# A change to a kernel

A Trainium2 kernel in raw Bass. Each change is traced through the code before it is run; then its result is given, and at the end why.

## The inputs

From the reference program:

~~~python
D_MODEL = 1024
BATCH = 1
SEQ = 512
DEPTH = 1
DEC_BATCH = 8
DEC_SEQ = 1
PAST_LEN = 4096
PAGE_SIZE = 128
N_META = 16
RET_HEADS = 4
RET_DK = 128
RET_DV = 256
RET_CHUNK = 128
MLA_HEADS = 8
Q_LORA = 384
KV_LORA = 256
NOPE_DIM = 64
ROPE_DIM = 32
QK_DIM = NOPE_DIM + ROPE_DIM
V_DIM = 64
ATTN_BLOCK = 128
D_FF = 4 * D_MODEL
ROPE_BASE = 10000.0
EPS = 1e-6
RET_QK_W = RET_HEADS * RET_DK
RET_V_W = RET_HEADS * RET_DV
MLA_V_W = MLA_HEADS * V_DIM
SPLITS = (RET_QK_W, RET_QK_W, RET_V_W, RET_V_W, Q_LORA, KV_LORA, ROPE_DIM, D_MODEL, D_MODEL)
IN_W = sum(SPLITS)
kernel_name = "retnet_mla_gated_hybrid_step"
_drawn_inputs = setup_inputs
def setup_inputs(seed: int = 0) -> dict:
    key = jax.random.key(seed)
    ks = jax.random.split(key, 22)
    n_pages = PAST_LEN // PAGE_SIZE
    used = DEC_BATCH * n_pages
    n_pool = used + max(1, used // 4)
    f32 = jnp.float32
    nrm = lambda k, shape, s: jax.random.normal(k, shape, f32) * s
    gain = lambda k, shape: 1.0 + 0.02 * jax.random.normal(k, shape, f32)
    page_table = jax.random.permutation(ks[5], n_pool)[:used].reshape(DEC_BATCH, n_pages).astype(jnp.int32)
    return {
        'x_prompt': nrm(ks[0], (BATCH, SEQ, D_MODEL), 1.0),
        'x_sample': nrm(ks[1], (DEC_BATCH, DEC_SEQ, D_MODEL), 1.0),
        'cache_ckv': nrm(ks[2], (DEPTH, n_pool, PAGE_SIZE, KV_LORA), 1.0),
        'cache_krope': nrm(ks[3], (DEPTH, n_pool, PAGE_SIZE, ROPE_DIM), 1.0),
        'state_ret': nrm(ks[4], (DEPTH, DEC_BATCH, RET_HEADS, RET_DK, RET_DV), 0.3),
        'page_table': page_table,
        'meta_tokens': nrm(ks[6], (N_META, D_MODEL), 1.0),
        'norm_mix': gain(ks[7], (DEPTH, D_MODEL)),
        'w_in': nrm(ks[8], (DEPTH, D_MODEL, IN_W), D_MODEL ** -0.5),
        'g_qa': gain(ks[9], (DEPTH, Q_LORA)),
        'w_qb': nrm(ks[10], (DEPTH, Q_LORA, MLA_HEADS * QK_DIM), Q_LORA ** -0.5),
        'g_kva': gain(ks[11], (DEPTH, KV_LORA)),
        'w_uk': nrm(ks[12], (DEPTH, KV_LORA, MLA_HEADS, NOPE_DIM), KV_LORA ** -0.5),
        'w_uv': nrm(ks[13], (DEPTH, KV_LORA, MLA_HEADS, V_DIM), KV_LORA ** -0.5),
        'g_qn': gain(ks[14], (DEPTH, QK_DIM)),
        'g_kn': gain(ks[15], (DEPTH, QK_DIM)),
        'w_ret_o': nrm(ks[16], (DEPTH, RET_V_W, D_MODEL), RET_V_W ** -0.5),
        'w_mla_o': nrm(ks[17], (DEPTH, MLA_V_W, D_MODEL), MLA_V_W ** -0.5),
        'w_out': nrm(ks[18], (DEPTH, D_MODEL, D_MODEL), D_MODEL ** -0.5),
        'norm_ffn': gain(ks[19], (DEPTH, D_MODEL)),
        'w_up': nrm(ks[20], (DEPTH, D_MODEL, D_FF), D_MODEL ** -0.5),
        'w_down': nrm(ks[21], (DEPTH, D_FF, D_MODEL), D_FF ** -0.5),
    }
def setup_inputs(seed=0):
    import zlib
    import numpy as np
    out = dict(_drawn_inputs(seed))
    spreads = {}
    factors = {'cache_ckv': 3.962,
     'cache_krope': 7.271,
     'g_qa': 8.0,
     'g_kva': 2.81,
     'g_qn': 8.0,
     'g_kn': 8.0,
     'norm_ffn': 3.236}
    for name, (base, spread) in spreads.items():
        noise = np.random.default_rng([zlib.crc32(name.encode()), seed]).standard_normal(out[name].shape)
        drawn = base * np.exp(spread * noise) if base else spread * noise
        out[name] = __import__('jax').numpy.asarray(drawn.astype(out[name].dtype))
    for name, factor in factors.items():
        out[name] = (out[name] * factor).astype(out[name].dtype)
    return out
~~~

## The kernel

This version passes the check below. Parts that the changes do not touch are left out, as marked.

~~~python
import numpy as np
import concourse.bass as bass
from concourse import mybir
F32 = mybir.dt.float32
F32R = mybir.dt.float32r
I32 = mybir.dt.int32
BF16 = mybir.dt.bfloat16
ALU = mybir.AluOpType
ACT = mybir.ActivationFunctionType
AX = mybir.AxisListType
P = 128
D = 1024
KD = D // P
N_META, SEQ = 16, 512
NPROMPT = N_META + SEQ
# ... lines 16 to 24 left out
MH, QL, KVL, ND, RD, VD = 8, 384, 256, 64, 32, 64
QK = ND + RD
# ... lines 27 to 34 left out
    at, out = 0, {}
# ... lines 36 to 48 left out
        self.nc, self.at = nc, at
# ... lines 50 to 59 left out
def rsqrt(dve, y, t, tmp, chain, at, done):
    dve.tensor_scalar(y.bitcast(I32), t.bitcast(I32), -0.5, float(0x5F3759DF), ALU.mult, ALU.add).then_inc(chain, 1)
    for n in range(3):
# ... lines 63 to 67 left out
        dve.scalar_tensor_tensor(y, tmp, 1.5, y, ALU.add, ALU.mult).then_inc(chain if n < 2 else done, 1)
def rsqrt_step(dve, i, y, t, tmp, chain, at, done):
    if i == 0:
        dve.tensor_scalar(y.bitcast(I32), t.bitcast(I32), -0.5, float(0x5F3759DF), ALU.mult, ALU.add).then_inc(chain, 1)
# ... lines 72 to 77 left out
    else:
        dve.scalar_tensor_tensor(y, tmp, 1.5, y, ALU.add, ALU.mult).then_inc(done if i == 9 else chain, 1)
def project_tokens(nc, m, ps, ring, att):
# ... lines 81 to 110 left out
    sums, means, inv = ([p(f"{x}{n}", [P, NT, MH]) for n in range(2)] for x in ("qk_sums", "qk_means", "qk_inv"))
# ... lines 112 to 125 left out
    refq, warm, inv_done, rope_step, rope_done, k_roped, stored = (
        sem("p1_" + s) for s in ("rsqrtq", "warm", "inv_done", "rope_step", "rope_done", "k_roped", "stored"))
# ... lines 128 to 131 left out
    turned = ps[1][:].rearrange("p b n -> p (b n)")[:, 0:5 * P].rearrange("p (k n) -> p k n", k=5)
    rx_ps = ps[2][:].rearrange("p b n -> p (b n)")
    def sync(sp):
# ... lines 135 to 150 left out
        for src, dp, ds in ((m.ctok, m.o_ckv_p, m.o_ckv_s), (m.krtok, m.o_kr_p, m.o_kr_s)):
            sp.dma_start(dp[0:4 * P, :].rearrange("(t p) r -> p t r", p=P), src[:, 0:4, :]).then_inc(stored, 16)
            sp.dma_start(dp[4 * P:NPROMPT, :], src[0:TAIL, 4, :]).then_inc(stored, 16)
# ... lines 154 to 160 left out
    def scalar(act):
        def z_evac(t):
            n, d = TILES[t][1], z_ps[t]
            act.wait_ge(z_done, t + 1)
            nc.scalar.activation(z1[0:n, t, 0:QL], d[0:n, 0, 0:QL], ACT.Copy, scale=rtok[0:n, t:t + 1]).then_inc(z_out, 1)
            nc.scalar.activation(z1[0:n, t, QL:W1N], d[0:n, 1, 0:W1N - QL], ACT.Copy, scale=rtok[0:n, t:t + 1]).then_inc(z_out, 1)
# ... lines 167 to 171 left out
        def turned_hi(t):
            t0, n = TILES[t]
            act.wait_ge(tr_done, t + 1)
            nc.scalar.activation(qch[:, :, t0:t0 + n], turned[:, :, 0:n], ACT.Copy).then_inc(qc_hi, 1)
        def small_hi(j):
            dst, src = ((wqh, wqr), (ukh, ukr), (uvh, uvr))[j]
            act.wait_ge(small_in[j], 16)
            nc.scalar.activation(dst[:], src[:], ACT.Copy).then_inc(sm_hi, 1)
        def q_evac(t):
            n, d = TILES[t][1], ps[3 - t % 2]
            act.wait_ge(q_done, t + 1)
            nc.scalar.activation(m.q[0:n, t, :].rearrange("p (b n) -> p b n", b=2), d[0:n, :, 0:MH * QK // 2], ACT.Copy).then_inc(q_out, 1)
# ... lines 184 to 186 left out
        def kv_evac(t):
# ... lines 188 to 190 left out
            nc.scalar.activation(m.k[0:n, t, :, 0:ND], heads, ACT.Copy).then_inc(kv_out, 1)
            nc.scalar.activation(m.v[0:n, t, :], d[0:n, 1, :], ACT.Copy).then_inc(kv_out, 1)
# ... lines 193 to 195 left out
        nc.scalar.activation(krm[:], krs[:], ACT.Copy).then_inc(warm, 1)
        act.wait_ge(gmix_in, 16)
        for k in range(KD):
            act.wait_ge(x_in[k], 16)
            nc.scalar.activation(m.xh[:, k, :], xr[:, k, :], ACT.Copy, scale=c("gmix")[:, k:k + 1]).then_inc(x_hi, 1)
            act.wait_ge(w1_in[k], 16)
            nc.scalar.activation(w1h[:, k, :], w1r[:, k, :], ACT.Copy).then_inc(w1_hi, 1)
# ... lines 203 to 215 left out
        for t in range(NT):
            n = TILES[t][1]
            nc.scalar.activation(diag[0:n, t, 0:n], c("ident")[0:n, 0:n], ACT.Copy, scale=rtok[0:n, t:t + 1]).then_inc(diag_set, 1)
# ... lines 219 to 221 left out
        nc.scalar.activation(m.rx[:], rx_ps[:, 0:T], ACT.Copy).then_inc(rx_set, 1)
# ... lines 223 to 240 left out
    def gpsimd(pool):
        pool.wait_ge(consts_in, 32)
        cs, sn = c("cos"), c("sin")
        for t, (t0, n) in enumerate(TILES):
# ... lines 245 to 252 left out
            nc.gpsimd.tensor_tensor(m.krtok[0:n, t, 16:32], rt[0:n, 2, 0, :], rt[0:n, 3, 0, :], ALU.add).then_inc(kr_done, 1)
# ... lines 254 to 258 left out
        for t, (t0, n) in enumerate(TILES):
# ... lines 260 to 270 left out
            nc.gpsimd.tensor_tensor(b, rt[0:n, 2], rt[0:n, 3], ALU.add).then_inc(rope_done, 1)
    def vector(dve):
# ... lines 273 to 276 left out
        for k in range(KD):
# ... lines 278 to 282 left out
            if k:
                dve.wait_ge(x_sq, k + 1)
                wait(dve, x_sum, k - 1)
                dve.tensor_tensor(xsum[:], xsum[:], xsq[:, k % 2, :], ALU.add).then_inc(x_sum, 1)
# ... lines 287 to 289 left out
        dve.tensor_scalar(t_tok[:, 0:4], ps[3][:, 0, 0:4], 1.0 / D, EPS, ALU.mult, ALU.add).then_inc(rms_in, 1)
        dve.tensor_scalar(t_tok[0:n4, 4:5], ps[3][0:n4, 0, 4:5], 1.0 / D, EPS, ALU.mult, ALU.add).then_inc(rms_in, 1)
# ... lines 292 to 298 left out
        def inverse_rms(i):
            a, b = GROUPS[i]
            for t in range(a, b):
                n = TILES[t][1]
                dve.wait_ge(ss_done, 2 * t + 2)
                dve.tensor_scalar(uu[0:n, t, 0:1], ss[0:n, t, 0:1], 1.0 / QL, EPS, ALU.mult, ALU.add).then_inc(t1_ready, 1)
                dve.tensor_scalar(uu[0:n, t, 1:2], ss[0:n, t, 1:2], 1.0 / KVL, EPS, ALU.mult, ALU.add).then_inc(t1_ready, 1)
# ... lines 306 to 317 left out
        def turned_lo(t):
            t0, n = TILES[t]
            dve.wait_ge(qc_hi, t + 1)
            dve.tensor_tensor(qcl[:, :, t0:t0 + n], turned[:, :, 0:n], qch[:, :, t0:t0 + n].bitcast(F32), ALU.subtract).then_inc(qc_lo, 1)
        def reduce(x, t):
            n, u = TILES[t][1], NT * x + t
            dve.wait_ge(sq_done, u + 1)
            dve.tensor_reduce(sums[x][0:n, t], sq[0:n, u % 2, :, 0:ND] if x else sq[0:n, u % 2], AX.X, ALU.add).then_inc(red_done, 1)
        def inverse(x, part):
# ... lines 327 to 329 left out
            if x:
                dve.wait_ge(krm_done, 1)
                dve.scalar_tensor_tensor(means[x][:, a:b], sums[x][:, a:b], 1.0 / QK, krm[:, a:b].unsqueeze(2).to_broadcast([P, b - a, MH]),
                                         ALU.mult, ALU.add).then_inc(mean_done, 1)
            else:
                dve.tensor_scalar(means[x][:, a:b], sums[x][:, a:b], 1.0 / QK, EPS, ALU.mult, ALU.add).then_inc(mean_done, 1)
            dve.wait_ge(mean_done, i + 1)
            rsqrt(dve, inv[x][:, a:b], means[x][:, a:b], sums[x][:, a:b], refq, RSQRT_STEPS * i, inv_done)
            dve.wait_ge(inv_done, i + 1)
# ... lines 339 to 362 left out
        dve.tensor_scalar(krm[:], krs[:], 1.0 / QK, EPS, ALU.mult, ALU.add).then_inc(krm_done, 1)
# ... lines 364 to 376 left out
    def tensor(pe):
# ... lines 378 to 385 left out
        def turn(t):
# ... lines 387 to 390 left out
            for j in range(5):
                src = qan[t % 2][0:n, j * P:(j + 1) * P] if j < 3 else m.ctok[0:n, t, (j - 3) * P:(j - 2) * P]
                mm = nc.tensor.transpose(turned[:, j, 0:n], src, c("ident")[0:n, 0:n])
# ... lines 394 to 421 left out
        for t, (t0, n) in enumerate(TILES):
            mm = nc.tensor.matmul(ps[3][0:n, 0, t:t + 1], xsum[:, t0:t0 + n], c("ones")[:, 0:1], start=True, stop=True, skip_group_check=True)
# ... lines 424 to 435 left out
        for t, (t0, n) in enumerate(TILES):
            mm = nc.tensor.matmul(rx_ps[:, t0:t0 + n], c("ones")[0:n, :], diag[0:n, t, 0:n], start=True, stop=True, skip_group_check=True)
# ... lines 438 to 464 left out
NQ = SEQ // P
STEPS = MH * (NQ + 2)
# ... lines 467 to 472 left out
class PromptAttention:
    def __init__(self, nc, m, ps, ring, z_out):
        self.nc, self.m, self.ps, self.ring, self.d_z = nc, m, ps, ring, z_out
        sem = nc.alloc_semaphore
        p = Plan(nc, m.b0)
        self.probs, self.probs_t = ([p(f"{x}{n}", shape) for n in range(2)] for x, shape in (("probs", [P, NPROMPT]), ("probs_t", [P, NQ, P])))
        self.identb, self.maskb = p("ident_b", [P, P], BF16), p("mask_b", [P, P], BF16)
        self.short, self.short_t, self.short_v = p("short_probs", [P, NQ, MH, N_META]), p("short_probs_t", [P, NQ, P]), p("short_values", [P, NQ, MH * VD])
        self.gq = p("gq", [P, 1])
        self.neg, self.total, self.inv = (p(x, [P, 4]) for x in ("neg_max", "total", "inv_total"))
# ... lines 483 to 497 stand in the diff
    def step(self, i):
        if not 0 <= i < STEPS:
            return None, None
        h, x = divmod(i, NQ + 2)
        return h, x - 2
    def normalize(self, dve, h):
        n, m = TILES[4][1], self.m
        for of, inv in zip((m.q[:].rearrange("p t (h d) -> p t h d", h=MH), m.k[:]), m.qk_inv):
# ... lines 506 to 511 stand in the diff
        ring = self.ring
        wait(sp, ring.lo_done, g - 1)
        sp.dma_start(ring.raw[g % 2][:], self.m.d_wmain[retention_tile(g)]).then_inc(ring.loaded[g % 2], 16)
    def store(self, sp, g):
        sp.wait_ge(self.half_out, 2 * g + 2)
        sp.dma_start(self.d_z[:, g, :], self.staged[:, g % 4, :]).then_inc(self.stored[g % 4], 16)
    def split_hi(self, act, g):
# ... lines 519 to 521 left out
        self.nc.scalar.activation(ring.hi[s][:], ring.raw[s][:], ACT.Copy).then_inc(ring.hi_done, 1)
# ... lines 523 to 526 left out
    def evacuate(self, dve, half):
# ... lines 528 to 531 left out
        else:
            dve.wait_ge(self.half_done, g + 1)
            if g >= 4:
                dve.wait_ge(self.stored[g % 4], 16 * (g // 4))
        at = slice(b * HT, (b + 1) * HT)
        self.nc.vector.tensor_tensor(self.staged[:, g % 4, at], self.ps[3][:, b, 0:HT], m.rx[:, at], ALU.mult).then_inc(self.half_out, 1)
    def eighth(self, pe, n):
# ... lines 539 to 542 left out
        if quarter == 0:
            pe.wait_ge(ring.lo_done, g + 1)
            wait(pe, self.half_out, half - 1)
# ... lines 546 to 549 left out
        if quarter == 3:
            mm.then_inc(ring.product if b else self.half_done, 1)
# ... lines 552 to 568 left out
    def tensor(self, pe):
        nc, m, ps, flat = self.nc, self.m, self.ps, self.flat
        ident = m.const("ident")
        def buffer_free(i):
            h, t = self.step(i - 2)
            if h is None:
# ... lines 575 to 579 left out
            else:
                pe.wait_ge(self.exp_done, NQ * h + t + 1)
        def queries(i, h):
            pe.wait_ge(self.normed, 4 * h + 2)
            for t, (t0, n) in enumerate(TILES):
                mm = nc.tensor.transpose(flat[i % 2][0:QK, t0:t0 + n], m.q[0:n, t, QK * h:QK * (h + 1)], ident[0:n, 0:n])
            mm.then_inc(self.tq, 1)
        def keys(i, h):
            pe.wait_ge(self.normed, 4 * h + 4)
            for t, (t0, n) in enumerate(TILES):
                mm = nc.tensor.transpose(flat[i % 2][0:QK, t0:t0 + n], m.k[0:n, t, h, :], ident[0:n, 0:n])
            mm.then_inc(self.tk, 1)
        def scores(i, h, t):
            to, q, k = flat[i % 2], self.qts[h % 2][0:QK, N_META + t * P:N_META + (t + 1) * P], self.kts[h % 2]
            own, end = N_META + t * P, N_META + (t + 1) * P
# ... lines 595 to 597 left out
            pe.wait_ge(self.mask_set, 2)
            for a, e in ((0, min(end, BANK)), (BANK, end)):
                if a < e:
                    nc.tensor.matmul(to[:, a:e], q, k[0:QK, a:e], start=True, stop=False)
                    a = max(a, own)
                    mm = nc.tensor.matmul(to[:, a:e], self.identb[:], self.maskb[:, a - own:e - own], start=False, stop=True)
# ... lines 604 to 620 stand in the diff
            h, t = self.step(i)
            if h is not None:
                buffer_free(i)
                if t == -2:
                    queries(i, h)
                elif t == -1:
                    keys(i, h)
                else:
                    scores(i, h, t)
# ... lines 630 to 636 stand in the diff
            h, t = self.step(i - LAG_TURN)
            if h is not None and t >= 0:
                turn(h, t)
        pe.wait_ge(self.exp_done, NQ * MH)
        pe.wait_ge(self.short_done, NQ * MH)
        for t in range(NQ):
            mm = nc.tensor.transpose(ps[0][:, 0, t * P:(t + 1) * P], self.short[:, t].rearrange("p h n -> p (h n)"), ident)
        mm.then_inc(self.short_turned, 1)
    def short_place(self, t):
        return (self.ps[0][:, 1, :], self.ps[1][:, 0, :], self.ps[1][:, 1, :], self.ps[2][:, 0, :])[t]
    def short_values(self, pe):
# ... lines 648 to 679 stand in the diff
            act.wait_ge(self.tq, h + 1)
            act.wait_ge(self.gq_done, 1)
            nc.scalar.activation(self.qts[h % 2][0:QK, :], flat[i % 2][0:QK, 0:T], ACT.Copy, scale=self.gq[0:QK, :]).then_inc(self.q_ready, 1)
            act.wait_ge(self.q_ready, h + 1)
            nc.scalar.activation(m.q_new[0:QK, h, :], self.qts[h % 2][0:QK, NPROMPT:T], ACT.Copy).then_inc(self.q_new, 1)
        def exp(i, h, t):
            u, end = NQ * h + t, N_META + (t + 1) * P
            act.wait_ge(self.max_done, u + 1)
            wait(act, self.pt_done, u - 1)
            wait(act, self.short_done, u - 1)
            wait(act, self.inv_done, u - 3)
            nc.scalar.activation(self.probs[u % 2][:, 0:end], flat[i % 2][:, 0:end], ACT.Exp, bias=self.neg[:, u % 4:u % 4 + 1],
                                 accum_out=self.total[:, u % 4:u % 4 + 1]).then_inc(self.exp_done, 1)
# ... lines 693 to 700 stand in the diff
                queries(i, h)
            if i == 0:
                nc.scalar.activation(self.identb[:], m.const("ident"), ACT.Copy).then_inc(self.mask_set, 1)
                nc.scalar.activation(self.maskb[:], m.const("mask"), ACT.Copy).then_inc(self.mask_set, 1)
# ... lines 705 to 707 left out
            if h is not None and t >= 0:
                exp(i, h, t)
            h, t = self.step(i - LAG_TURN)
            if h is not None and t >= 0:
                take_turned(h, t)
    def vector(self, dve):
        nc, m, ps, flat = self.nc, self.m, self.ps, self.flat
        dve.scalar_tensor_tensor(self.gq[0:QK, :], m.const("gqn")[0:QK, :], QK ** -0.5, m.const("gkn")[0:QK, :], ALU.mult, ALU.mult).then_inc(self.gq_done, 1)
        def keys(i, h):
# ... lines 717 to 719 left out
            dve.tensor_copy(m.k_new[0:QK, h, :], self.kts[h % 2][0:QK, NPROMPT:T]).then_inc(self.q_new, 1)
        def maximum(i, h, t):
            u, end = NQ * h + t, N_META + (t + 1) * P
            dve.wait_ge(self.s_done, u + 1)
            wait(dve, self.exp_done, u - 3)
            dve.tensor_reduce(self.neg[:, u % 4:u % 4 + 1], flat[i % 2][:, 0:end], AX.X, ALU.max, negate=True).then_inc(self.max_done, 1)
# ... lines 726 to 741 stand in the diff
            h, t = self.step(i)
            if i == 1:
                keys(i, h)
            for half in self.halves_between(eighths_after(i - 2), eighths_after(i - 1)):
# ... lines 746 to 751 left out
            elif h is not None and t >= 0:
                maximum(i, h, t)
            h, t = self.step(i - 1)
            if h is not None and t >= 0:
                invert(h, t)
# ... lines 757 to 763 stand in the diff
WQN = 4 * ND + 4
def decode_attention(nc, m, ps, ring, att, rest):
    sem = nc.alloc_semaphore
    p = Plan(nc, m.b0)
# ... lines 768 to 790 left out
    uvr = Plan(nc, m.b0 + 4 * (16 + 13) * T)("uv_raw2", [P, 2, MH * VD])
# ... lines 792 to 809 left out
    (st_step, st_turned, st_head, st_spread, sm_done, p_done, pv_done, crow_done, acc_out, lsel_done, fin_done, rl_done,
     lat_done, o_done, o_out) = (sem("p3_" + x) for x in (
         "st_step", "st_turned", "st_head", "st_spread", "sm_done", "p_done", "pv_done", "crow_done", "acc_out",
         "lsel_done", "fin_done", "rl_done", "lat_done", "o_done", "o_out"))
    c = m.const
# ... lines 815 to 820 left out
    with nc.Block(no_gpsimd_drain=True) as block:
        @block.sync
        def _(sp):
# ... lines 824 to 841 left out
            def sequence(b, x2):
                for g in range(NGR):
                    pages = table_row(NGR * b + g)
                    keys(NGR * b + g, g % 2, pages)
                    if g == 0:
                        sp.wait_ge(cv_in, 16 * NPG * b)
                        sp.wait_ge(pv_done, 1 * b)
                        new_row(b, x2)
                    values(x2, g, pages)
            for g in range(2):
                keys(g, g % 2, table_row(g), first=True)
            att.load_short(sp)
            att.sync(sp)
            sp.wait_ge(att.pv_out, NQ * MH)
            for g in range(2):
                values(0, g, table_row(g))
            for g in range(14, 16):
                att.store(sp, g)
            rest.fetch(sp, 0)
            rest.fetch(sp, 1)
            sp.wait_ge(crow_set, 1)
            new_row(0, 0)
            for g in range(2, NGR):
# ... lines 865 to 871 stand in the diff
                for x2 in (1, 0):
                    sequence(2 * twice + 2 - x2, x2)
            sequence(NB - 1, 1)
            sp.wait_ge(kr_sq, NB * NGR)
# ... lines 876 to 879 left out
            sp.wait_ge(pv_done, NB)
            sp.dma_start(uvr[:], m.d_uv).then_inc(uv_in, 16)
            def close(slot):
                if slot == 7:
                    sp.wait_ge(pv_done, NB + 1)
# ... lines 885 to 889 left out
        def _(pool):
# ... lines 891 to 909 left out
            nc.gpsimd.memset(att.short_v[:], 0.0).then_inc(att.short_set, 1)
# ... lines 911 to 917 left out
        def _(act):
            att.scalar(act)
            att.take_short(act)
            att.tail_scalar(act, 0)
            act.wait_ge(set_in, 48)
# ... lines 923 to 934 stand in the diff
                if not isinstance(b, int) or b >= 2:
                    act.wait_ge(k_done, NPG * (b - 1))
                for dst, src in ((wqh, qah), (wql, qal)):
                    for f in range(2):
                        nc.scalar.activation(of_sequence(dst, b)[:, :, f, 4 * ND:WQN], src[:, :, 4 * f:4 * f + 4, bass.ds(b, 1)].rearrange("p r h o -> p r (h o)")
                                             .bitcast(F32), ACT.Copy).then_inc(wq_done, 1)
            def hi(n, half, j, first=False):
# ... lines 942 to 944 left out
                nc.scalar.activation(cth[:, j, :], ct[:, half, j, 0:KVL], ACT.Copy).then_inc(ct_hi, 1)
            def square(n, half, j, first=False):
# ... lines 947 to 951 left out
                nc.scalar.activation(sn[:, half, j], d[:, :, 4 * ND:WQN], ACT.Copy).then_inc(k_free, 1)
            def exp(b):
                act.wait_ge(sm_done, b + 1)
                act.wait_ge(pv_done, b + 1)
                nc.scalar.activation(pall[:, :, 0:MH], s_less[:, 0:NPG, :], ACT.Exp).then_inc(p_done, 1)
                nc.scalar.activation(pself[0:1, 0:MH], s_less[0:1, NPG, :], ACT.Exp).then_inc(crow_done, 1)
            def take_acc(b):
                act.wait_ge(pv_done, b + 2)
                nc.scalar.activation(accs[:], acc_ps[:, 0:KVL + 1], ACT.Copy).then_inc(acc_out, 1)
            def group(b, g, half, closes=False, first=False, final=False):
                n = NGR * b + g
                for j in range(GP):
# ... lines 964 to 969 left out
                    if j == 2:
# ... lines 971 to 973 left out
                        nc.scalar.activation(kt[:], turn_ps, ACT.Copy).then_inc(kt_done, 1)
# ... lines 975 to 1005 left out
        def _(dve):
# ... lines 1007 to 1016 left out
            dve.wait_ge(att.q_new, 2 * MH)
            for j in range(GP):
                dve.tensor_copy(qrope[RD * j:RD * j + RD, :, j, :], m.q_new[ND:QK].rearrange("p h b -> p b h")).then_inc(rope_set, 1)
            dve.tensor_tensor(prod[0:QK], m.q_new[0:QK].rearrange("p h b -> p b h"), m.k_new[0:QK].rearrange("p h b -> p b h"),
# ... lines 1021 to 1040 left out
            def sums(n, g, j):
                dve.wait_ge(sq_done, 4 * n + j + 1)
                to = ssq[:, GP * g + j, :] if isinstance(g, int) else ssq[:, bass.ds(GP * g + j, 1), :].rearrange("p o h -> p (o h)")
                dve.tensor_reduce(to, k2[:, j].rearrange("p b h d -> p (b h) d"), AX.X, ALU.add).then_inc(red_done, 1)
            def gather(n, g, half, b):
                four = slice(GP * g, GP * g + GP) if isinstance(g, int) else bass.ds(GP * g, GP)
                dve.wait_ge(kr_sq, n + 1)
                dve.tensor_reduce(kr4[:, four], kr2[:], AX.X, ALU.add).then_inc(kred, 1)
                dve.wait_ge(k_free, 4 * n + 4)
                dve.wait_ge(rope_done, n + 1)
                dve.tensor_tensor(sraw[:, bass.ds(b % 2, 1), four, :].rearrange("p o g h -> p (o g) h"), sn[:, half].rearrange("p g b h -> p g (b h)"),
                                  rope_ps[half].rearrange("p (g h) -> p g h", g=GP), ALU.add).then_inc(rope_free, 1)
            def norms(b):
                dve.wait_ge(kred, NGR * (b + 1))
                dve.tensor_scalar(kr4[:], kr4[:], 1.0 / QK, EPS, ALU.mult, ALU.add).then_inc(norm, 1)
                dve.wait_ge(norm, CH * b + 1)
                dve.wait_ge(red_done, NPG * (b + 1))
                dve.scalar_tensor_tensor(t3[:], ssq[:], 1.0 / QK, kr4[:].unsqueeze(2).to_broadcast([P, NPG, MH]), ALU.mult, ALU.add).then_inc(norm, 1)
# ... lines 1059 to 1071 left out
            def max_of_heads(b):
# ... lines 1073 to 1075 left out
                dve.tensor_scalar(mdiag[:], c("ident")[0:MH, 0:MH], mcol[:], None, ALU.mult).then_inc(st_head, 1)
# ... lines 1077 to 1106 left out
                        l_parts(b - 1)
                    if closes and (g, j) == (5, 3):
                        latent(b - 1)
                gather(n, g, half, b)
# ... lines 1111 to 1117 stand in the diff
            for b in range(1, NB - 1):
                for g in range(NGR):
                    group(b, g, g % 2, closes=True)
# ... lines 1121 to 1145 left out
            def output():
                dve.wait_ge(o_done, 1)
                dve.tensor_copy(m.ot[:, :, NPROMPT:T], acc_ps[:, 0:MH // 2 * NB].rearrange("p (k b) -> p k b", b=NB)).then_inc(o_out, 1)
            rest.vector(dve, close)
        @block.tensor
        def _(pe):
# ... lines 1152 to 1155 left out
            pe.wait_ge(att.q_new, 2 * MH)
            for r in range(2):
                for h in range(MH):
                    mm = nc.tensor.matmul(ab_ps[:, (r * MH + h) * NB:(r * MH + h + 1) * NB], ukt[0:ND, h, r * P:(r + 1) * P],
# ... lines 1160 to 1174 stand in the diff
                pe.wait_ge(ct_lo, 4 * n + j + 1)
                if not first or j >= 2:
                    pe.wait_ge(k_free, 4 * n + j - 1)
                for f in range(2):
# ... lines 1179 to 1183 left out
            def turn_rope(n, half, first=False):
# ... lines 1185 to 1187 left out
                nc.tensor.transpose(turn_ps, krc[:].rearrange("p g r -> p (g r)"), c("ident")).then_inc(kr_turned, 1)
            def rope(n, b, half, early=False):
                pe.wait_ge(kt_done, n + 1)
                if early:
                    pe.wait_ge(att.half_out, 32)
# ... lines 1193 to 1196 left out
            def values(b, x2, turn):
# ... lines 1198 to 1200 left out
                for g in range(NGR):
                    for j in range(GP):
                        nc.tensor.matmul(acc_ps[32 * j:32 * j + 32, 0:KVL + 1], pall[:, GP * g + j, :], cv[x2][:, GP * g + j, :],
                                         start=(g == 0), stop=False, skip_group_check=True)
# ... lines 1205 to 1207 left out
                nc.tensor.matmul(acc_ps[0:32, 0:KVL + 1], pself[:], crow[:, x2, :], start=False, stop=False, skip_group_check=True).then_inc(pv_done, 1)
            def turn_max(b):
                pe.wait_ge(st_step, 2 * b + 2)
                nc.tensor.transpose(st_ps[0:MH, 0:P], mx[:], c("ident")).then_inc(st_turned, 1)
# ... lines 1212 to 1214 left out
            def finish(b):
                pe.wait_ge(lsel_done, b + 1)
                for r in range(2):
                    nc.tensor.matmul(fin_ps[:, r * MH:(r + 1) * MH], accs[:, r * P:(r + 1) * P], c("sel"), start=True, stop=True,
                                     skip_group_check=True)
                nc.tensor.matmul(fin_ps[:, 2 * MH:3 * MH], c("ones"), lsel[:], start=True, stop=True,
                                 skip_group_check=True).then_inc(fin_done, 1)
# ... lines 1222 to 1264 left out
            def output():
                pe.wait_ge(lat_done, NB + 1)
                pe.wait_ge(uv_in, 16)
                for h in range(MH):
                    for r in range(2):
                        mm = nc.tensor.matmul(acc_ps[64 * (h % 2):64 * (h % 2) + VD, (h // 2) * NB:(h // 2 + 1) * NB],
                                              uvr[:, r, h * VD:(h + 1) * VD], lat[:, r, :, h], start=(r == 0), stop=(r == 1),
                                              skip_group_check=True)
# ... lines 1273 to 1288 left out
def wait(engine, semaphore, value):
    if not isinstance(value, int) or value > 0:
        engine.wait_ge(semaphore, value)
# ... lines 1292 to 1300 left out
class Chain:
    def __init__(self, nc, ps, ring, stages, sp_end=None, ahead=False, lead=1, then=None):
        self.nc, self.ps, self.ring, self.stages, self.sp_end, self.ahead, self.lead, self.then = nc, ps, ring, stages, sp_end, ahead, lead, then
# ... lines 1304 to 1307 left out
        for stage, after in zip(self.stages, self.stages[1:] + [self.then]):
# ... lines 1309 to 1317 left out
    def hi(self, act, stage, i, s):
# ... lines 1319 to 1321 left out
        self.nc.scalar.activation(ring.hi[s][:, 0:nk, :], ring.raw[s][:, 0:nk, :], ACT.Copy).then_inc(ring.hi_done, 1)
# ... lines 1323 to 1333 left out
    def sync(self, sp, more=None):
# ... lines 1335 to 1338 left out
        for stage, after in self.each():
            if stage.sp_start:
                stage.sp_start(sp)
            lead = self.lead if stage is self.stages[0] else 1
            for i in range(1, lead):
                for s in range(2):
                    self.fetch(sp, stage, i, s, ring.base + 2 * i + s)
                    if more and stage is self.stages[0]:
# ... lines 1347 to 1357 left out
    def scalar(self, act, more=None):
        def pair(stage, i, later):
            for s in range(2):
# ... lines 1361 to 1364 left out
                if more and stage is self.stages[0] and isinstance(i, int) and i < self.lead:
# ... lines 1366 to 1369 left out
        for stage, after in self.each():
            if stage.act_start:
                stage.act_start(act)
            lead = self.lead if stage is self.stages[0] else 1
# ... lines 1374 to 1390 left out
        for stage, after in self.each():
# ... lines 1392 to 1399 left out
    def tensor(self, pe, before=None, more=None):
        nc, ring, ps = self.nc, self.ring, self.ps
        def pair(stage, i, before=None):
# ... lines 1403 to 1420 left out
        for stage, after in self.each():
# ... lines 1422 to 1430 left out
        for stage, after in self.each():
# ... lines 1432 to 1446 left out
class GatedRetention:
    def __init__(self, nc, m, ps, ring, z_in, v_new, after):
        self.nc, self.m, self.ps, self.ring, self.d_z, self.d_v, self.after = nc, m, ps, ring, z_in, v_new, after
# ... lines 1450 to 1466 left out
        (self.rot_in, self.sw_in, self.rot_t, self.rotated, self.tok_turned, self.qd_done, self.tok_out, self.sc_done, self.sm_done,
         self.u_done, self.s_done, self.o_done, self.o_out, self.sq_done, self.sd_in, self.masks, self.grown, self.snew,
         self.refine, self.y_done, self.on_done, self.back, self.xr_done, self.xr_hi, self.xr_lo, self.st_out, self.sn_out,
         self.ss_set, self.eps_done, self.half_done, self.half_out, self.sig_done, self.silu_done, self.gate_done, self.z_in, self.v_out, self.vb_in, self.quad_done, self.quad_out) = (sem("ret_" + x) for x in (
# ... lines 1471 to 1541 left out
    def tensor(self, pe, close, half_free, keys_free):
        nc, m, ps, ring, rows, starts = self.nc, self.m, self.ps, self.ring, self.rows, self.starts
        kr, qr, ident = self.kr, self.qr, m.const("ident")
        NO = NT + 1
        def gate(slot, quarter):
            g, b = divmod(slot, 2)
            s = g % 2
            if quarter == 0:
# ... lines 1550 to 1552 left out
                wait(pe, self.half_out, slot - 1)
# ... lines 1554 to 1557 left out
            if quarter == 3:
                mm.then_inc(ring.product if b else self.half_done, 1)
# ... lines 1560 to 1578 left out
        def scores(h, t):
            n, t0 = rows[t], starts[t]
            to = self.score_place(t)
# ... lines 1582 to 1589 left out
            nc.tensor.matmul(to[0:n, 0:n], kr[:, t0:t0 + n], qr[:, t0:t0 + n], start=True, stop=True,
                             skip_group_check=True).then_inc(self.sc_done, 1)
            pe.wait_ge(self.tok_out, self.copies * h + 2 * t + 2)
            nc.tensor.matmul(to[:, P:P + DV], self.kd[0:n, t, :], self.vt[0:n, t, :], start=True, stop=True,
                             skip_group_check=True).then_inc(self.u_done, 1)
# ... lines 1595 to 1607 left out
        def new_outputs(h):
# ... lines 1609 to 1611 left out
            for b in range(NB):
                at = 32 * (b % 4)
                mm = nc.tensor.matmul(ps[2][at:at + 32, NT % 2, 0:DV], self.qm[:, b, :], self.sd[:, b, :], start=(b < 4), stop=(b >= 4),
                                      skip_group_check=True)
            mm.then_inc(self.quad_done, 1)
        def sum_quarters(h):
            pe.wait_ge(self.quad_out, h + 1)
            nc.tensor.matmul(ps[2][0:NB, NT % 2, 0:DV], m.const("sel"), self.quads[:], start=True, stop=True).then_inc(self.o_done, 1)
# ... lines 1620 to 1657 left out
    def split_hi(self, act, g):
# ... lines 1659 to 1664 left out
        self.nc.scalar.activation(ring.hi[s][:], ring.raw[s][:], ACT.Copy).then_inc(ring.hi_done, 1)
# ... lines 1666 to 1672 left out
    def scalar(self, act, close):
        nc, m, ps, ring, rows = self.nc, self.m, self.ps, self.ring, self.rows
        NO = NT + 1
        def sigmoid(g):
            act.wait_ge(self.half_out, 2 * g + 2)
# ... lines 1678 to 1683 left out
        def tokens(h, t):
            n = rows[t]
            act.wait_ge(self.tok_turned, NO * h + t + 1)
            if t < NT:
                decay = 2 * h + (t == NT - 1)
                nc.scalar.activation(self.kd[0:n, t, :], ps[0][0:n, t % 2, 0:P], ACT.Copy,
                                     scale=m.const("kdecay")[0:n, decay:decay + 1]).then_inc(self.tok_out, 1)
                nc.scalar.activation(self.vt[0:n, t, :], ps[0][0:n, t % 2, P:3 * P], ACT.Copy).then_inc(self.tok_out, 1)
            else:
                wait(act, self.v_out, 16 * h)
                nc.scalar.activation(self.vdt[:], ps[0][0:NB, t % 2, P:3 * P], ACT.Copy).then_inc(self.tok_out, 1)
        def grow(h):
            act.wait_ge(self.sd_in, 16 * h + 16)
            nc.scalar.activation(self.sd[:], self.sd[:], ACT.Copy, scale=m.const("gamma")[:, 3 * h + 2:3 * h + 3]).then_inc(self.grown, 1)
        def take(h, t):
            n = rows[t]
            act.wait_ge(self.o_done, NO * h + t + 1)
            nc.scalar.activation(self.osb[0:n, t, :], ps[2][0:n, t % 2, 0:DV], ACT.Copy).then_inc(self.o_out, 1)
# ... lines 1702 to 1747 left out
        nc, m, ps, ring, rows, starts = self.nc, self.m, self.ps, self.ring, self.rows, self.starts
# ... lines 1749 to 1952 left out
def feed_forward(nc, m, ps, ring):
# ... lines 1954 to 1962 left out
    scaled, y_done, y_out = (sem("ff_" + s) for s in ("scaled", "y_done", "y_out"))
# ... lines 1964 to 1966 left out
    ms_done, mean_done, inv_done = (sem("ff_" + s) for s in ("ms_done", "mean_done", "inv_done"))
# ... lines 1968 to 2024 left out
class Memory:
# ... lines 2026 to 2036 left out
        self.q_new, self.k_new = p("q_new", [P, MH, NB]), p("k_new", [P, MH, NB])
        self.xh, self.xl = p("x_hi", [P, KD, T], F32R), p("x_lo", [P, KD, T], F32R)
        self.ot_at = p.at
        self.ot = p("o_mla", [P, MH * VD // P, T])
# ... lines 2041 to 2043 left out
        p.at = self.small_end
# ... lines 2045 to 2060 left out
    def const(self, name):
        at, n = CONST[name]
        return self.consts[:, at:at + n]
def program(nc, d):
    m = Memory(nc, d)
    ps = [nc.alloc_psum_tensor(f"ps{i}", [P, 2, BANK], F32) for i in range(4)]
    ring = Ring(nc, m)
    z = nc.dram_tensor("z_scratch", [P, 4 * RH, T], F32, kind="Internal").ap()
    att = PromptAttention(nc, m, ps, ring, z)
# ... lines 2070 to 2084 left out
        at, n = CONST[name]
# ... lines 2086 to 2133 left out
        at, n = CONST[name]
# ... lines 2135 to 2159 left out
~~~

## The check

Each version is built for the chip and then run in the instruction-level simulator with its race detector on. The run must end, and the outputs must be finite and agree with the reference within bounds. A version can fail by a data race, a semaphore race, a deadlock, NaN or inf, wrong values, a read of memory that it has not written, or a refusal by the build. The simulator fills memory that was never written with NaN and refuses most reads of bytes that still belong to an earlier tile. The race detector takes semaphore waits and drains, with what follows from them, as order. Queue order serves between TensorE's matmuls and transposes, except in the row-tile case below; on another engine it does not order a compute instruction's write after an earlier compute instruction's read, whatever the distance. It also counts as data races, when nothing orders them, two engines on one PSUM bank and 32-partition quadrant, reads included; two matmuls from different row tiles of one tiling mode into one bank and quadrant; and two Pool instructions in which different Q7 cores both read or both write the same 16 partitions, the cores being counted from each operand's start partition. A wait on an engine's compute instruction covers its earlier compute instructions. Most reads of SBUF or PSUM bytes last written under another tensor's name are refused, padding included.

## Change 1, to the kernel above

~~~diff
--- before.py
+++ after.py
@@ -483,15 +483,15 @@
         assert p.at <= m.q_at
         p = Plan(nc, m.v_end)
         self.qts, self.kts = ([p(f"{x}t_head{n}", [P, T]) for n in range(2)] for x in "qk")
-        self.o_tok = p("o_mla_tok", [P, NQ, MH * VD])
+        self.even_t = p("probs_t_even", [P, NQ * (NQ + 1) // 2, P])
         assert p.at <= m.setup_at
         self.staged = Plan(nc, m.staged_at)("z_staged", [P, 4, T])
         (self.tq, self.tk, self.q_ready, self.k_ready, self.s_done, self.max_done, self.exp_done, self.inv_done, self.pt_done,
-         self.pt_out, self.pv_done, self.pv_out, self.gq_done, self.q_new, self.half_done, self.half_out, self.ot_turned,
-         self.ot_out, self.mask_set, self.short_set, self.short_in, self.short_done, self.short_turned, self.short_out, self.short_summed,
+         self.pt_out, self.pv_done, self.pv_out, self.gq_done, self.q_new, self.half_done, self.half_out, self.scaled,
+         self.mask_set, self.short_set, self.short_in, self.short_done, self.short_turned, self.short_out, self.short_summed,
          self.short_added, self.normed) = (sem("p2_" + x) for x in (
              "tq", "tk", "q_ready", "k_ready", "s_done", "max_done", "exp_done", "inv_done", "pt_done", "pt_out", "pv_done", "pv_out",
-             "gq_done", "q_new", "half_done", "half_out", "ot_turned", "ot_out", "mask_set", "short_set", "short_in", "short_done", "short_turned", "short_out", "short_summed",
+             "gq_done", "q_new", "half_done", "half_out", "scaled", "mask_set", "short_set", "short_in", "short_done", "short_turned", "short_out", "short_summed",
              "short_added", "normed"))
         self.stored = [sem(f"p2_stored{n}") for n in range(4)]
         self.flat = [ps[x][:].rearrange("p b n -> p (b n)") for x in range(2)]
@@ -506,6 +506,8 @@
             for rows, a, b in ((P, 0, 4), (n, 4, NT)):
                 part = of[0:rows, a:b, h, :]
                 self.nc.vector.tensor_tensor(part, part, inv[0:rows, a:b, h].unsqueeze(2).to_broadcast([rows, b - a, QK]), ALU.mult).then_inc(self.normed, 1)
+    def turned(self, h, t):
+        return self.probs_t[t % 2] if h % 2 else self.even_t[:, t * (t + 1) // 2:(t + 1) * (t + 2) // 2, :]
     def halves_between(self, before, after):
         return range(before // 4, after // 4)
     def fetch(self, sp, g):
@@ -604,17 +606,19 @@
             mm.then_inc(self.s_done, 1)
         def turn(h, t):
             u = NQ * h + t
-            pe.wait_ge(self.exp_done, u + 1)
+            pe.wait_ge(self.scaled, u + 1)
             wait(pe, self.pt_out, u)
             for j in range(t + 1):
                 mm = nc.tensor.transpose(ps[2][:, 0, j * P:(j + 1) * P], self.probs[u % 2][:, j * P:(j + 1) * P], ident)
             mm.then_inc(self.pt_done, 1)
         def values(h, t):
-            u = NQ * h + t
-            pe.wait_ge(self.pt_out, u + 1)
-            wait(pe, self.pv_out, u)
+            v = NQ * (h // 2) + t
+            pe.wait_ge(self.pt_out, NQ * h + t + 1)
+            wait(pe, self.pv_out, v)
             for j in range(t + 1):
-                mm = nc.tensor.matmul(ps[2][:, 1, 0:VD], self.probs_t[u % 2][:, j, :], m.v[:, j, VD * h:VD * (h + 1)], start=(j == 0), stop=(j == t))
+                for x in (h - 1, h):
+                    mm = nc.tensor.matmul(ps[2][VD * (x % 2):VD * (x % 2) + VD, 1, 0:P], m.v[:, j, VD * x:VD * (x + 1)], self.turned(x, t)[:, j, :],
+                                          start=(j == 0), stop=(j == t), skip_group_check=True)
             mm.then_inc(self.pv_done, 1)
         for i in range(ROUNDS):
             parts = list(range(max(eighths_after(i - 1), LEAD), eighths_after(i)))
@@ -630,7 +634,7 @@
             for n in parts[:1]:
                 self.eighth(pe, n)
             h, t = self.step(i - LAG_VALUES)
-            if h is not None and t >= 0:
+            if h is not None and t >= 0 and h % 2:
                 values(h, t)
             for n in parts[1:]:
                 self.eighth(pe, n)
@@ -648,32 +652,25 @@
         pe.wait_ge(self.short_out, 1)
         pe.wait_ge(self.short_in, 16 * MH)
         pe.wait_ge(self.pt_out, NQ * MH)
-        for t in range(NQ):
-            self.nc.tensor.matmul(self.short_place(t), self.short_t[:, t, :], self.short_v[:, t, :], start=True, stop=True).then_inc(self.short_summed, 1)
+        for p in range(NQ):
+            for t in range(NQ):
+                mm = self.nc.tensor.matmul(self.short_place(p)[:, t * P:(t + 1) * P], self.short_v[:, t, p * P:(p + 1) * P], self.short_t[:, t, :],
+                                           start=True, stop=True, skip_group_check=True)
+            mm.then_inc(self.short_summed, 1)
     def take_short(self, act):
         act.wait_ge(self.short_turned, 1)
         self.nc.scalar.activation(self.short_t[:].rearrange("p t n -> p (t n)"), self.ps[0][:, 0, :], ACT.Copy).then_inc(self.short_out, 1)
     def add_short(self, dve):
-        dve.wait_ge(self.pv_out, NQ * MH)
-        for t in range(NQ):
-            dve.wait_ge(self.short_summed, t + 1)
-            self.nc.vector.tensor_tensor(self.o_tok[:, t, :], self.o_tok[:, t, :], self.short_place(t), ALU.add).then_inc(self.short_added, 1)
+        dve.wait_ge(self.pv_out, NQ * MH // 2)
+        for p in range(NQ):
+            dve.wait_ge(self.short_summed, p + 1)
+            at = self.m.ot[:, p, N_META:NPROMPT]
+            self.nc.vector.tensor_tensor(at, at, self.short_place(p), ALU.add).then_inc(self.short_added, 1)
     def load_short(self, sp):
         sp.wait_ge(self.short_set, 1)
         for h in range(MH):
             sp.dma_start(self.short_v[N_META * h:N_META * (h + 1), :, VD * h:VD * (h + 1)],
                          self.m.v[0:N_META, 1:NT, VD * h:VD * (h + 1)]).then_inc(self.short_in, 16)
-    def turn_out(self, pe, t):
-        pe.wait_ge(self.short_added, NQ)
-        wait(pe, self.ot_out, t)
-        for k in range(NQ):
-            mm = self.nc.tensor.transpose(self.ps[2][:, 0, k * P:(k + 1) * P], self.o_tok[:, t, k * P:(k + 1) * P], self.m.const("ident"))
-        mm.then_inc(self.ot_turned, 1)
-    def take_out(self, act, t):
-        m = self.m
-        act.wait_ge(self.ot_turned, t + 1)
-        self.nc.scalar.activation(m.ot[:, :, N_META + t * P:N_META + (t + 1) * P], self.ps[2][:, 0, :].rearrange("p (k n) -> p k n", k=NQ),
-                                  ACT.Copy).then_inc(self.ot_out, 1)
     def scalar(self, act):
         nc, m, ps, flat = self.nc, self.m, self.ps, self.flat
         def queries(i, h):
@@ -693,8 +690,9 @@
         def take_turned(h, t):
             u = NQ * h + t
             act.wait_ge(self.pt_done, u + 1)
-            wait(act, self.pv_done, u - 1)
-            nc.scalar.activation(self.probs_t[u % 2][:, 0:t + 1, :], ps[2][:, 0, 0:(t + 1) * P].rearrange("p (j n) -> p j n", n=P), ACT.Copy).then_inc(self.pt_out, 1)
+            wait(act, self.pv_done, NQ * (h // 2) + t - 1 if h % 2 else NQ * (h // 2 - 1) + t + 1)
+            to = self.probs_t[t % 2][:, 0:t + 1, :] if h % 2 else self.turned(h, t)
+            nc.scalar.activation(to, ps[2][:, 0, 0:(t + 1) * P].rearrange("p (j n) -> p j n", n=P), ACT.Copy).then_inc(self.pt_out, 1)
         for i in range(ROUNDS):
             h, t = self.step(i)
             if t == -2:
@@ -726,16 +724,15 @@
         def invert(h, t):
             u = NQ * h + t
             dve.wait_ge(self.exp_done, u + 1)
-            wait(dve, self.pv_out, u - 3)
+            wait(dve, self.scaled, u - 3)
             dve.reciprocal(self.inv[:, u % 4:u % 4 + 1], self.total[:, u % 4:u % 4 + 1]).then_inc(self.inv_done, 1)
             dve.wait_ge(self.inv_done, u + 1)
             a = (t + 1) * P
             dve.tensor_scalar(self.short[:, t, h, :], self.probs[u % 2][:, a:a + N_META], self.inv[:, u % 4:u % 4 + 1], None, ALU.mult).then_inc(self.short_done, 1)
+            dve.tensor_scalar(self.probs[u % 2][:, 0:a], self.probs[u % 2][:, 0:a], self.inv[:, u % 4:u % 4 + 1], None, ALU.mult).then_inc(self.scaled, 1)
         def take_values(h, t):
-            u = NQ * h + t
-            dve.wait_ge(self.inv_done, u + 1)
-            dve.wait_ge(self.pv_done, u + 1)
-            dve.tensor_scalar(self.o_tok[:, t, VD * h:VD * (h + 1)], ps[2][:, 1, 0:VD], self.inv[:, u % 4:u % 4 + 1], None, ALU.mult).then_inc(self.pv_out, 1)
+            dve.wait_ge(self.pv_done, NQ * (h // 2) + t + 1)
+            dve.tensor_copy(m.ot[:, h // 2, N_META + t * P:N_META + (t + 1) * P], ps[2][:, 1, 0:P]).then_inc(self.pv_out, 1)
         for half in range(LEAD // 4):
             self.evacuate(dve, half)
         for i in range(ROUNDS):
@@ -757,7 +754,7 @@
             if t == 0 and h + 1 < MH:
                 self.normalize(dve, h + 1)
             h, t = self.step(i - LAG_VALUES)
-            if h is not None and t >= 0:
+            if h is not None and t >= 0 and h % 2:
                 take_values(h, t)
 GP = 4
 NGR = NPG // GP
@@ -865,7 +862,7 @@
                 pages = table_row(g)
                 keys(g, g % 2, pages)
                 values(0, g, pages)
-            sp.wait_ge(att.ot_turned, NQ)
+            sp.wait_ge(att.short_added, NQ)
             for n in range(4):
                 sp.wait_ge(att.stored[n], 64)
             with sp.Fori(0, NB // 2 - 1) as twice:
@@ -923,12 +920,9 @@
             for x in range(2):
                 for f in range(2):
                     nc.scalar.activation(wqh[:, x, :, f, 0:4 * ND], ukr[:, :, 4 * ND * f:4 * ND * (f + 1)], ACT.Copy).then_inc(uk_hi, 1)
-            att.take_out(act, 0)
             att.tail_scalar(act, 2)
             act.wait_ge(ab_out, 1)
             nc.scalar.activation(qah[:], qa[:], ACT.Copy).then_inc(ab_hi, 1)
-            for t in range(1, NQ):
-                att.take_out(act, t)
             act.wait_ge(ab_lo, 1)
             act.wait_ge(zeroed, 9)
             def place_q(b):
@@ -1111,7 +1105,7 @@
             with dve.Fori(0, NGR // 2) as pair:
                 for half in range(2):
                     group(0, 2 * pair + half, half)
-            dve.wait_ge(att.ot_turned, NQ)
+            dve.wait_ge(att.short_added, NQ)
             for n in range(4):
                 dve.wait_ge(att.stored[n], 64)
             dve.memset(cv[1][:, :, KVL:KVL + 1], 1.0).then_inc(ones_odd, 1)
@@ -1160,15 +1154,12 @@
                                           m.q_new[0:ND, h, :], start=True, stop=True, skip_group_check=True)
             mm.then_inc(ab_done, 1)
             att.tail_tensor(pe, 1)
-            att.turn_out(pe, 0)
+            pe.wait_ge(att.short_added, NQ)
             pe.wait_ge(rope_set, 5)
             nc.tensor.matmul(fin_ps[:, 0:NB * MH], c("ones")[0:QK, :], prod[0:QK].rearrange("p b h -> p (b h)"),
                              start=True, stop=True).then_inc(new_done, 1)
             for s in range(2, TAIL_HALVES):
                 att.tail_tensor(pe, s)
-                if s - 1 < NQ:
-                    att.turn_out(pe, s - 1)
-            pe.wait_ge(att.ot_out, NQ)
             pe.wait_ge(ab_out, 1)
             nc.tensor.matmul(acc_ps[:, 0:NB], c("ones"), c("sel"), start=True, stop=True).then_inc(pv_done, 1)
             def page(n, b, j, first=False):
~~~

### Trace

1. Hunks in order.
 - Setup: `o_tok` goes and `even_t` [P, 10, P] comes, in the plan at `m.v_end`. `ot_turned` and `ot_out` go and `scaled` comes.
 - `turned(h, t)` is new: odd heads use `probs_t[t % 2]`, even heads a slice of `even_t`.
 - PE: `turn` waits on `scaled`. `values` handles two heads at once, into ps[2] bank 1, partitions 0-63 and 64-127, and runs for odd heads only.
 - Short path: `short_values` is transposed and `add_short` adds into `m.ot`, waiting on `pv_out` at `NQ * MH // 2`. `turn_out` and `take_out` go.
 - ACT: `take_turned` has a new wait and destination.
 - DVE: `invert` also scales `probs`. `take_values` copies to `m.ot`, odd heads only.
 - Decode: SP and DVE waits on `ot_turned` become `short_added`. The ACT `take_out` calls go. PE's `turn_out` calls and `ot_out` wait become one `short_added` wait.

2. Space and slices of `even_t`. Old `o_tok` took 4*512*4 = 8192 bytes per partition and `even_t` takes 10*128*4 = 5120, so `assert p.at <= m.setup_at` gains slack. Slices for t = 0, 1, 2, 3 are 0:1, 1:3, 3:6 and 6:10. They are disjoint, each t+1 blocks long, and `take_turned` writes exactly t+1 blocks. Every block is written under its own name before `values` reads it.

3. Is `probs` scaled before it is transposed and before it is overwritten? `invert` waits on `exp_done` u+1 and `inv_done` u+1, then reads columns a:a+16 into `short` and rewrites 0:a with `.then_inc(self.scaled, 1)`. The two column ranges do not overlap. `turn` has `pe.wait_ge(self.scaled, u + 1)`. `exp` for u+2 waits `pt_done` u+1, which comes after the transpose of u and so after its scaling; its wait on `short_done` covers the other reader. `inv[u % 4]` is rewritten after `scaled` u-3, which counts u-4 done, and the short read lies before that on the same engine. These waits close the buffer.

4. Can `turn` on PE and `invert` on DVE block each other? `turn(u)` now needs DVE's scaling, issued at the round after the scores of u, once `maximum` of that round is through. PE prints `scores(i, h, t)` ahead of `turn` in a round. DVE's evacuations of that round concern `eighths_after(i - 1)`, earlier than it. `LAG_TURN` itself is left out; with a lag of 1 or 2 no cycle follows from the printed lines.

5. The counts of `take_turned`. For odd h, `probs_t[t % 2]` was last read by the pair index v = NQ*(h//2)+t-2, so the count needed is NQ*(h//2)+t-1, as written. At h=1: t=0 gives -1 and t=1 gives 0, skipped by `wait`; t=2 gives 1. At h=3: t=0 gives 3, which covers (1,2), and t=1 gives 4, which covers (1,3). At h=7, t=3, the count is 14, covering v=13, that is (7,1). For even h, slice t was last read at v = NQ*(h//2-1)+t, count one more: h=2, t=0 gives 1; h=6, t=3 gives 12; h=0 gives at most 0. Right throughout.

6. The `values` matmuls. lhsT is `m.v[:, j, ...]` [128, 64], rhs [128, 128], out 64 partitions by 128 columns, under one bank. With h=1, t=0: x=0 lands on partitions 0-63 and x=1 on 64-127. The interleaved groups with `start=(j == 0)` share a bank, but the Trainium skill's PSUM page says that groups in different quadrants of one bank are independent. K is 128 for both, so there is one row tile and only the column tiles differ. `pt_out` at NQ*h+t+1 for odd h covers the even head, since ACT produced it earlier. Reuse waits on `pv_out` v, which matches one copy per pair index.

7. The short path. `short_v[:, t, p * P:(p + 1) * P]` transposed times `short_t[:, t, :]` gives value columns by tokens, the layout of `m.ot[:, p, 16:528]`: 512 columns, equal to `short_place(p)`. Four starts in one bank clear bits, not data, and write disjoint columns; none accumulates later. `add_short` waits `NQ * MH // 2` = 16 and one `short_summed` per bank, so it reads after the copies and after the whole bank is written.

8. Removed guards. `short_added` at 4 follows `short_summed` and `pv_out`, so readers of `even_t`, `short_t`, `short_v` and of the four short banks are done for SP, DVE and PE. PE's new wait stands before `fin_ps`; with `turn_out` gone, ps[2] bank 0 has no later reader in attention. What else sits at `m.ot_at` while attention runs is in left-out lines, so nothing is claimed of it.

9. Does every wait on `pv_out` carry the new count? Its only increment in the printed lines is in `take_values`, which now runs under `t >= 0 and h % 2`: heads 1, 3, 5 and 7 with four t each, 16 in all. `values` asks at most v = 15, and `add_short` asks 16. In decode's `sync`, after `att.sync(sp)`, stands `sp.wait_ge(att.pv_out, NQ * MH)`. No hunk touches that line: the nearest SP hunk starts later, near `keys(g, g % 2, pages)`. It still asks 4*8 = 32, against a final value of 16.

10. Following that to the stall: SP never passes that line. Behind it are `values(0, g, ...)`, the `att.store` of g = 14 and 15, `rest.fetch` and `new_row(0, 0)`. DVE reaches `dve.wait_ge(att.stored[n], 64)`; the stores of g = 14 and 15 are the fourth on slots 2 and 3, so those semaphores stop at 48 and DVE stops too. The waits in `inverse` and `exp` on later semaphores are thus never met either. Could another increment lift `pv_out` to 32? The name belongs to the attention object and only `take_values` prints it; decode's own `pv_done` is a separate semaphore named with `p3_`.

11. Weighing. The arithmetic, layout, buffer reuse and bank use of the new pairing close by their waits. The stale count on SP does not: 32 wanted, 16 ever given, on every schedule. A race around the earlier writes of `m.ot` would be only possible and rests on unseen lines. The forecast is a hang, with SP standing at its `pv_out` wait and the other engines stopping behind it.

Verdict before the run: it deadlocks (chance of passing: 3 in 100).

### Result

The version deadlocked.

~~~text
DeadlockException: Deadlock detected!
simulate(): machine quiescent with 7 timeline(s) still parked — deadlock:
  The program has branches, so an instruction said to be still to come may never run.
  Core 0: SP is stuck at I-1612 (TensorLoad, kernel.py:826): p2_pv_out (Sem118) is 16 and must be >= 32. Everything found on this core that adds to it has run; DVE I-9306 (TensorCopy, kernel.py:735) is the last in program order.
  Core 0: ACT is stuck at I-20611 (FusedRegOps, just before kernel.py:939): p3_ct_in0_0 (Sem207) is 16 and must be >= 32. SP I-1774 (DMACopy, kernel.py:833) would add 16, but comes 49 instructions after I-1612, where SP is stuck; 14 more instructions would add to it.
  Core 0: PL is stuck at I-4617 (TensorTensor, kernel.py:890): p3_ct_hi (Sem224) is 8 and must be >= 9. ACT I-6108 (Activation, kernel.py:939) adds 1 on each pass of its loop, and ACT is stuck in that loop at I-20611; 233 more instructions would add to it.
  Core 0: PE is stuck at I-13095 (EventSemaphore, just before kernel.py:1186): p3_kt_done (Sem223) is 1 and must be >= 2. ACT I-6143 (Activation, kernel.py:968) would add 1, but comes 3 instructions after I-20611, where ACT is stuck; 58 more instructions would add to it.
  Core 0: DVE is stuck at I-20647 (FusedRegOps, just before kernel.py:1038): p3_sq_done (Sem228) is 6 and must be >= 7. ACT I-6115 (Activation, kernel.py:945) adds 1 on each pass of its loop, and ACT is stuck in that loop at I-20611; 235 more instructions would add to it.
~~~

## Trying a fix

Step 9 found this fault. The message confirms it: SP stands at I-1612 with `p2_pv_out` 16 against 32, after `TensorCopy` I-9306, the last increment. The repair must ask for `NQ * MH // 2`; no other printed wait on `pv_out` keeps the old count.

~~~diff
--- before.py
+++ after.py
@@ -850,5 +850,5 @@
             att.load_short(sp)
             att.sync(sp)
-            sp.wait_ge(att.pv_out, NQ * MH)
+            sp.wait_ge(att.pv_out, NQ * MH // 2)
             for g in range(2):
                 values(0, g, table_row(g))
~~~

Sixteen is the final count, reached by the last copy of heads 6 and 7, so SP still waits for every `values` matmul and every earlier `invert`, as before. The later waits on `short_added` and on `stored` at 64 can then be met. The remaining risk is a second fault in decode, such as an ordering that the removed `ot_turned` and `ot_out` waits supplied, or an unseen tenant at `m.ot_at`. A pass is the likelier outcome. Chance of passing: 77 in 100.

The patched version passed the check.

The run confirms that the stalled wait was the only fault the check could find; the patched version was not run on a chip. The patch cures the fault: SP again waits for the last `take_values` copy and no longer. It adds no order and gives up no part of the change, and the printed lines show no other place to mend. The risk named at `m.ot_at` did not show in the simulator.

## Why change 1 failed

The rule is arithmetic in the code: a wait for at least a count is met only if the increments can reach that count. Before the change `take_values` ran for all eight heads, so the total on SP's line was exact.

A chip would hang too (not run); the Trainium skill's page "Debugging Trainium Hangs" lists unsatisfiable semaphore waits as a cause.

The trace in hindsight. The forecast was right and for the real cause. Step 9 decided it.

Step 10 has two false details. "DVE reaches `dve.wait_ge(att.stored[n], 64)`" is wrong: DVE stopped earlier, with `p3_sq_done` at 6 and 7 needed, in the groups printed before that wait. "The waits in `inverse` and `exp`" is wrong for the printed `inverse`, which belongs to `project_tokens`, a phase already over.

Step 4 rested on an unseen `LAG_TURN` and step 8 left `m.ot_at` open; the patched version, which differs from the failing one only in this wait, shows no deadlock or race there in the simulator.

To carry over. When a change makes an increment run fewer times, recount the semaphore's final value and search every engine's program for waits on it, including later phases that the diff does not touch.
